# A change to a kernel

A Trainium2 kernel in raw Bass. Each change is traced through the code before it is run; then its result is given, and at the end why.

## The inputs

From the reference program:

~~~python
D_MODEL = 1024
BATCH = 1
SEQ = 256
DEPTH = 1
GRID_W = 64
CTX_LEN = 256
EPS = 1e-6
N_MOD = 6
D_HY = 512
HY_ORDER = 2
HY_BANDS = 16
HY_EMB = 1 + 2 * HY_BANDS
HY_FFN = 64
HY_DECAY_TARGET = 1e-2
HY_FAST_PCT = 0.3
HY_SLOW_PCT = 1.5
NA_HEADS = 8
HEAD_DIM = 64
D_NA = NA_HEADS * HEAD_DIM
WIN_ROWS = 8
WIN_COLS = 16
ROPE_THETA = 10000.0
NEG_INF = -1e30
PEER_HEADS = 8
PEER_N_KEYS = 128
PEER_N_EXPERTS = PEER_N_KEYS * PEER_N_KEYS
PEER_TOPK = 16
PEER_D_KEY = 256
PEER_D_HALF = PEER_D_KEY // 2
PEER_BLOCK = 128
COL_HY = 0
COL_Q = COL_HY + 3 * D_HY
COL_K = COL_Q + D_NA
COL_V = COL_K + D_NA
COL_G_HY = COL_V + D_NA
COL_G_NA = COL_G_HY + D_MODEL
N_PROJ = COL_G_NA + D_MODEL
DEPTH_2 = 2
N_HEADS = 8
HEAD_DIM_2 = 128
N_KV_HEADS = 2
Q_PER_KV = N_HEADS // N_KV_HEADS
ATTN_WIDTH = N_HEADS * HEAD_DIM_2
KV_WIDTH = N_KV_HEADS * HEAD_DIM_2
IDX_HEADS = 8
IDX_DIM = 64
TOPK_MAX = 256
Q_BLOCK = 128
ROPE_THETA_2 = 500000.0
ROPE_FRACTION = 4
SSD_EXPAND = 2
SSD_HEAD_DIM = 64
def setup_inputs(seed=0):
    out = dict(first_inputs(seed))
    for name, value in second_inputs(seed + 1).items():
        if name != "x":
            out[name + "_2"] = value
    return out
def setup_inputs(seed=0):
    import zlib
    import numpy as np
    out = dict(_drawn_inputs(seed))
    spreads = {}
    factors = {'q_norm_g': 5.428,
     'k_norm_g': 4.98,
     'na_rpb': 13.408,
     'ssd_conv_b_2': 4.934,
     'ssd_norm_w_2': 3.517,
     'ffn_conv_b_2': 5.364,
     'norm_final_w_2': 8.05,
     'hy_sin_freq': 3.373,
     'norm_ffn_w_2': 4.513}
    for name, (base, spread) in spreads.items():
        noise = np.random.default_rng([zlib.crc32(name.encode()), seed]).standard_normal(out[name].shape)
        drawn = base * np.exp(spread * noise) if base else spread * noise
        out[name] = jnp.asarray(drawn.astype(out[name].dtype))
    for name, factor in factors.items():
        out[name] = (out[name] * factor).astype(out[name].dtype)
    return out
~~~

## The kernel

This version passes the check below. Parts that the changes do not touch are left out, as marked.

~~~python
import math
from contextlib import ExitStack
import numpy as np
import concourse.bass as bass
from concourse import mybir
from concourse.alu_op_type import AluOpType as ALU
ACT = mybir.ActivationFunctionType
F32 = mybir.dt.float32
F32R = mybir.dt.float32r
I32 = mybir.dt.int32
U32 = mybir.dt.uint32
AX = mybir.AxisListType.X
P = 128
SEQ, D = 256, 1024
TT = SEQ // P
KD = D // P
# ... lines 17 to 19 left out
D_HY, NA_HEADS, HD = 512, 8, 64
# ... lines 21 to 27 left out
SSD_INNER, SSD_H, SSD_P, SSD_G, SSD_N = 2048, 32, 64, 4, 128
# ... lines 29 to 35 left out
BANKS = 8
# ... lines 37 to 40 left out
def chunked(w, nk, nn):
    K, N = w.shape
# ... lines 43 to 74 left out
def hyena_constants():
    L = SEQ
# ... lines 77 to 97 left out
    tt = np.linspace(0.0, 1.0, L, dtype=np.float32)[:, None]
# ... lines 99 to 113 left out
def lay_out(i):
# ... lines 115 to 129 left out
    small = lambda v: np.pad(v[:, None], ((0, P - v.shape[0]), (0, 0)))
# ... lines 131 to 189 left out
def psum_banks(order):
    bank, before, held, r = {}, {}, [0] * BANKS, 0
# ... lines 192 to 198 left out
        bank[(name, i)], before[(name, i)] = b, held[b]
        held[b] += 1
    return bank, before
def psum_order():
    g = []
    add = lambda name, n=1, first=0: g.extend((name, first + i) for i in range(n))
# ... lines 205 to 229 left out
    add("mix", 8), add("mT", 4), add("gb", 2), add("mT", 4, 4), add("wout", 4)
    add("hfT", KD)
    for q in range(4):
        for i in range(4):
            g.append(("pq", 4 * q + i))
            if 4 * q + i == 0:
                add("hfrow", 4)
        g.append(("ps", q))
    add("ps", 4, 4)
    add("gb2", 2)
# ... lines 240 to 252 stand in the diff
                g.extend([(L + "y", i - 1), (L + "yo", i - 1)])
            g.extend([(L + "gate", i), (L + "gate", i + 1), (L + "y", i)])
        i = SSD_G * TT
        g.extend([(L + "y", i - 1), (L + "yo", i - 1)])
        add(L + "pa", 4), add(L + "yT", 16), add(L + "ps", 2), add(L + "mT", 4), add(L + "ps", 2, 2)
        add(L + "mT", 4, 4), add(L + "wo", 4)
# ... lines 259 to 264 stand in the diff
LATE_AFTER = [("mix", 1), ("mix", 3), ("mix", 5), ("mix", 7)] + [("mT", KD - 1)] * 4
LATE_AT = [2, 4, 6, 8, 9, 10, 11, 12]
def weight_order(turn):
    w = []
    def rows(name, out, n, groups, k_parts=4, l=None, first=0, split=True, width=CHUNK):
        for j in range(n):
            a, b = groups(j)
            for k in range(k_parts):
                ends = k == k_parts - 1
                w.append((name, l, first + j * k_parts + k, width, turn[(out, b)] + 1 if ends else turn[(out, a)],
# ... lines 275 to 297 left out
        L = f"L{l}."
# ... lines 299 to 315 left out
class Progress:
    def __init__(self, eng, steps):
        self.eng, self.steps, self.n, self.last = eng, steps, 0, None
    def done(self, ins):
        self.n += 1
        ins.then_inc(self.steps, 1)
        self.last = (self.steps, self.n)
    def reaches(self, ins, sem, value):
        ins.then_inc(sem, 1)
        self.last = (sem, value)
    def settle(self):
        self.eng.wait_ge(*self.last)
def build(nc, d, where, out):
    ctx = ExitStack()
    sb = lambda n, cols, rows=P, dt=F32: ctx.enter_context(nc.sbuf_tensor(n, [rows, cols], dt))
# ... lines 331 to 334 left out
    wplan = weight_order(turn)
    split_chunks = [c for c, w in enumerate(wplan) if w[6]]
    split_turn = {c: n for n, c in enumerate(split_chunks)}
# ... lines 338 to 351 left out
    dve_junk = sb("dve_junk", D)
    small = sb("small_values", 1024)
    ARENA = 24520
    arena = sb("arena", ARENA)
# ... lines 356 to 362 left out
    def area(at, *shape):
        n = int(np.prod(shape))
        assert at + n <= ARENA, (at, n)
        ap = arena[:, at:at + n]
        if len(shape) == 2:
            ap = ap.rearrange("p (a b) -> p a b", b=shape[1])
        if len(shape) == 3:
            ap = ap.rearrange("p (a b c) -> p a b c", b=shape[1], c=shape[2])
        return ap
    def sm(at, n):
        return small[:, at:at + n]
    ident, upto, ones, zeros = K("ident"), K("upto"), K("ones"), K("causal")[:, 0:P]
# ... lines 375 to 382 left out
    adt = sm(500, 64)
    acs_s, last_s = sm(564, 64), sm(628, 32)
    eacs, dstate = sm(724, 64), sm(788, 32)
    negA = sm(820, 32)
    lnw = sm(852, 4)
    gsum, gstd, ginv = sm(856, 8), sm(864, 8), sm(872, 8)
# ... lines 389 to 395 left out
    def S(name):
        if name not in sems:
            sems[name] = ctx.enter_context(nc.semaphore(name))
        return sems[name]
# ... lines 400 to 416 left out
    def used(c):
        if c in dot_turn:
            return S("ada_dots"), dot_turn[c] + 1
        return (psum_filled, wplan[c][4]) if wplan[c][5] else (weights_used, inner_turn[c] + 1)
    class SplitStream:
        def __init__(self, step):
            self.step, self.n = step, 0
        def before(self, n):
            while self.n < len(split_chunks):
                c = split_chunks[self.n]
                freed = [c - RING]
                if self.n >= SPLIT_RING:
                    freed.append(split_chunks[self.n - SPLIT_RING])
                if max(wplan[f][4] for f in freed) > n or (c >= second_block and n <= turn[("acc", 3)]):
# ... lines 431 to 437 stand in the diff
    def bank(name, i):
        return psum[:, bank_of[(name, i)], :]
    def wait_filled(eng, name, i):
        due(eng, name, i)
        eng.wait_ge(psum_filled, turn[(name, i)] + 1)
    def read_value(name, i):
        return bank_read[bank_of[(name, i)]], before_of[(name, i)] + 1
    def wait_read(eng, name, i):
        due(eng, name, i)
        eng.wait_ge(*read_value(name, i))
# ... lines 448 to 450 left out
    A_G = A_K + 5120
    A_R = A_G + 2048
# ... lines 453 to 464 left out
    G = area(A_G, 2, D)
# ... lines 466 to 482 left out
    qkv = area(A_R + 3072, TT, 1536)
# ... lines 484 to 553 left out
    dot_junk = [dve_junk[:], area(A_CTX + 16 + 2 * BATCH * P, D)]
    oh = area(A_CTX + 16 + 2 * BATCH * P + D, 2, 256)
    qkv2 = area(0, TT, 2048)
    small2 = area(4096, TT, 104)
    qkT = area(4352, 10, SEQ)
    qiT = area(6912, 5, SEQ)
    isc, iscw = area(8192, TT, SEQ), area(8704, TT, SEQ)
    kid = area(9216, TT, P)
    madd = area(9216, TT, SEQ)
    pr = area(9728, 8, SEQ)
    prT = area(11776, TT, D)
    AT_AT = KD
# ... lines 566 to 576 stand in the diff
        return acs_rows[l:l + 1, first:first + 4 * P].to_broadcast([P, 4 * P])
    st = area(12032, 4, 512)
    zs = area(14080, TT, SSD_INNER)
    xbcT = area(18176, 24, SEQ)
# ... lines 581 to 589 left out
    def index_heads(b_):
        if b_ < 2:
            return 0, P, list(range(b_, IDX_HEADS, 2))
        first = 4 * ((b_ - 2) // 2) + b_ % 2
# ... lines 594 to 606 left out
    def _(sp):
        for c, (name, l, i, n, *_) in enumerate(wplan):
# ... lines 609 to 615 left out
            if c >= RING:
                if c - RING in split_turn:
                    sp.wait_ge(*low_done(split_turn[c - RING]))
# ... lines 619 to 624 left out
    def _(pe):
        state = {"turn": 0, "chunk": 0}
        def open_(name, i, early=False):
            if not early:
                assert turn[(name, i)] == state["turn"], (name, i, order[state["turn"]])
                state["turn"] += 1
            if before_of[(name, i)]:
                pe.wait_ge(bank_read[bank_of[(name, i)]], before_of[(name, i)])
            return bank(name, i)
        def close(ins):
            ins.then_inc(psum_filled, 1)
# ... lines 636 to 647 left out
        def chunk_used(ins):
            assert not wplan[state["chunk"] - 1][5]
            ins.then_inc(weights_used, 1)
        mm = lambda o, a, b, start, stop: nc.tensor.matmul(o, a, b, start=start, stop=stop, skip_group_check=True)
# ... lines 652 to 667 left out
        def columns_of_rows(name, l, outs, srcs, k_parts=4, nk=2, before=None, early=False,
                            ready=None):
            o = [open_(*g, early=early) for g in outs]
            for kp in range(k_parts):
                if before and kp == k_parts // 2:
                    before()
                if ready:
                    for k in range(nk * kp, nk * kp + nk):
                        ready(k)
                w = take(name, l)
                for n, g in enumerate(outs):
                    m = rows_mm(o[n], srcs[n] + nk * kp, nk, g[1] % 2, w, 512, kp == 0, kp == k_parts - 1)
                    if kp == k_parts - 1:
                        close(m)
                if kp < k_parts - 1:
                    chunk_used(m)
            if early:
                state["turn"] += len(outs)
# ... lines 686 to 691 left out
        def transposes(name, i, srcs):
            o = open_(name, i)
            for j, s in enumerate(srcs):
                n = s.shape[0]
                m = nc.tensor.transpose(o[0:s.shape[-1], j * n:(j + 1) * n], s, ident[0:n, 0:n])
            close(m)
# ... lines 698 to 761 left out
        for m_ in range(12):
# ... lines 763 to 862 left out
        columns_of_rows("w_out", None, [("wout", 0), ("wout", 1)], [0, 0], early=True,
                        before=lambda: merged_turned("mT", merged, 1, 2), ready=lambda k: wait_read(pe, "mT", k))
        columns_of_rows("w_out", None, [("wout", 2), ("wout", 3)], [0, 0])
        pe.wait_ge(S("tile_scaled"), 2)
# ... lines 867 to 873 left out
        for q_ in range(4):
            for m_ in range(4 * q_, 4 * q_ + 4):
                feature_mm("w_pq", None, "pq", m_, None if m_ else lambda k: pe.wait_ge(S("modulated_lo"), 2 * KD + k + 1))
# ... lines 877 to 885 left out
        for q_ in range(4):
            key_scores(1, q_)
        gate_rows("gb2", 24, 2)
        for t in range(TT):
# ... lines 890 to 899 left out
            for half in range(2):
                close(mm(acc[half][:, 0:8], zeros, ident[:, 0:8], False, True))
        for l in range(LAYERS):
            L = f"L{l}."
            pe.wait_ge(*((S("tile_scaled"), 6) if l else (S("scaled"), 2)))
            for k in range(KD):
                transposes(L + "hT", k, [xs[:, t, tile(k)] for t in range(TT)])
            for c in range(4):
                columns_of_rows("w2_qkv", l, [(L + "qkv", 2 * c), (L + "qkv", 2 * c + 1)], [0, 0],
                                ready=None if c else lambda k: wait_read(pe, L + "hT", k))
            w = take("w2_small", l)
            for t in range(TT):
# ... lines 912 to 923 stand in the diff
                t, n_keys, heads_b = index_heads(b_)
                per = len(heads_b)
                o = open_(L + "is", b_)
                for j, h in enumerate(heads_b):
                    s_ = slice(64 * (h % 2), 64 * (h % 2) + 64)
# ... lines 929 to 936 stand in the diff
                    o = open_(L + "s", 2 * t + b_)
                    for j in range(per):
                        h = b_ * per + j
# ... lines 940 to 950 stand in the diff
                    o = open_(L + "o", 2 * t + c)
                    for kt in range(t + 1):
                        m = mm(o, qkv2[:, kt, 1280 + c * P:1280 + (c + 1) * P], prT[:, kt, 512 * c:512 * c + 512],
                               kt == 0, kt == t)
                    close(m)
            z_columns(0)
            for h in range(10):
                wait_read(pe, L + "qT", h)
            scores(0)
# ... lines 960 to 979 stand in the diff
                for g in range(4):
# ... lines 981 to 989 stand in the diff
                o = open_(L + "y", i)
                for h in range(HPG):
                    m = mm(o[:, SSD_P * h:SSD_P * (h + 1)], Lm[:, i % 2, tile(h)],
                           Xdt[:, c, 512 * g + SSD_P * h:512 * g + SSD_P * (h + 1)], h == 0, h == HPG - 1)
                close(m)
                if c:
                    wait_read(pe, L + "st", g)
# ... lines 997 to 1011 stand in the diff
            columns_of_rows("w2_ps", l, [(L + "ps", 2), (L + "ps", 3)], [0, 0], 8, early=True,
                            before=lambda: merged_turned(L + "mT", merged2, 0, 3 + 2 * l))
            columns_of_rows("w2_o", l, [(L + "wo", 0), (L + "wo", 1)], [0, 0], early=True,
                            before=lambda: merged_turned(L + "mT", merged2, 1, 4 + 2 * l),
                            ready=lambda k: wait_read(pe, L + "mT", k))
            columns_of_rows("w2_o", l, [(L + "wo", 2), (L + "wo", 3)], [0, 0])
            pe.wait_ge(S("tile_scaled"), 4 + 4 * l)
            for k in range(KD):
                transposes(L + "fT", k, [xs[:, t, tile(k)] for t in range(TT)])
            down = [open_(L + "dn", n, early=True) for n in range(4)]
# ... lines 1022 to 1046 left out
    def _(act):
        a = Progress(act, S("scalar_steps"))
        A = nc.scalar.activation
# ... lines 1050 to 1053 left out
        def weights_high(n, c):
            act.wait_ge(weights_in[c % RING], 16 * (c // RING + 1))
            if n >= SPLIT_RING:
                act.wait_ge(*used(split_chunks[n - SPLIT_RING]))
# ... lines 1058 to 1061 left out
        streams[id(act)] = SplitStream(weights_high)
# ... lines 1063 to 1065 left out
        def read_out(name, i, out_, in_, func=ACT.Copy, **kw):
            wait_filled(act, name, i)
            a.reaches(A(out_, in_, func, **kw), *read_value(name, i))
# ... lines 1069 to 1141 left out
        for m_ in range(12):
            wait_filled(act, "zhy", m_)
            a.reaches(A(zcT[:, m_, :], bank("zhy", m_)[:, 0:SEQ], ACT.Identity, bias=hy_bias[:, m_:m_ + 1],
                        scale=V("cw", 12 + m_)), S("hy_first_tap"), m_ + 1)
# ... lines 1146 to 1178 left out
        for h in range(NA_HEADS + 1):
            if h < NA_HEADS:
                for t in range(TT):
                    due(act, "nas", 2 * h + t)
# ... lines 1183 to 1185 left out
                    read_out("nas", 2 * h + t, nap[h % 2][:, t, :], bank("nas", 2 * h + t), ACT.Exp,
                             bias=amax[:, 2 * h + t:2 * h + t + 1],
                             accum_out=asum[:, 2 * h + t:2 * h + t + 1])
            if h == 0:
                act.wait_ge(S("c_row_in"), 16)
# ... lines 1191 to 1206 stand in the diff
            read_out("hfrow", n, xs[:, n // 2, 512 * (n % 2):512 * (n % 2) + 512], bank("hfrow", n))
        def key_scores_out(i):
            read_out("ps", i, scr[:, 4 * i:4 * i + 4, :], bank("ps", i).rearrange("p (a b) -> p a b", b=P))
        for q_ in range(4):
            for m_ in (4 * q_ + 1, 4 * q_ + 3):
                read_out("pq", m_, pqT[:, m_, :], bank("pq", m_)[:, 0:SEQ])
            key_scores_out(q_)
        for q_ in range(4, 8):
            key_scores_out(q_)
        for n in range(2):
            read_out("gb2", n, G[:, 1, 512 * n:512 * n + 512], bank("gb2", n))
# ... lines 1218 to 1222 left out
        for q, (n0, n1) in enumerate(batches):
            cols_q = slice(n0 % TOPK, (n1 - 1) % TOPK + 1)
            act.wait_ge(S("pair_dot"), n1)
# ... lines 1226 to 1243 left out
        for l in range(LAYERS):
            L = f"L{l}."
            due(act, L + "hT", 0)
            if l == 0:
                for half in range(2):
                    act.wait_ge(S("x_updated"), 3 + half)
                    hs = slice(512 * half, 512 * half + 512)
                    a.done(A(xs[:, 1, hs], x[:, 1, hs], ACT.Square, accum_out=ss[:, 1 + 2 * half:2 + 2 * half]))
                    a.settle()
                    if half == 0:
                        a.done(A(mean_half[:, 1:2], ss[:, 1:2], ACT.Identity, scale=1.0 / D, bias=K("epscol")))
                a.reaches(A(std[:, 1:2], ss[:, 3:4], ACT.Sqrt, scale=1.0 / D, bias=mean_half[:, 1:2]), S("std_ready"), 2)
            scaled_high(L + "hT", KD, f"mixw{l}")
            for n in range(8):
                read_out(L + "qkv", n, qkv2[:, n % 2, 512 * (n // 2):512 * (n // 2) + 512], bank(L + "qkv", n))
            for t in range(TT):
                read_out(L + "small", t, small2[:, t, :], bank(L + "small", t)[:, 0:104])
            act.wait_ge(S("rows_in"), 48)
            for m_ in range(24):
# ... lines 1263 to 1272 stand in the diff
            act.wait_ge(S("dt_abs"), l + 1)
            a.done(A(u64, u64, ACT.Exp, scale=-1.0))
# ... lines 1275 to 1284 stand in the diff
                act.sem_inc(S("exp2"), 1)
            def attended_out(t):
                if t:
                    for c in range(KVH):
                        wait_filled(act, L + "o", c)
                for b_ in range(2 * t + 2):
                    kt, half = b_ // 2, b_ % 2
                    read_out(L + "p", 2 * t + b_, prT[:, kt, 512 * half:512 * half + 512], bank(L + "p", 2 * t + b_))
                for c in range(KVH):
                    read_high(L + "o", 2 * t + c, a_hi[:, AT_AT + 4 * c:AT_AT + 4 * c + 4, t * P:(t + 1) * P],
# ... lines 1295 to 1316 stand in the diff
                    read_out(L + "X", 4 * t + q_, X[:, t, 512 * q_:512 * q_ + 512], bank(L + "X", 4 * t + q_))
            read_out(L + "Brow", 0, Brow, bank(L + "Brow", 0))
            act.wait_ge(S("acs_stored"), 16 * (l + 1))
# ... lines 1320 to 1327 stand in the diff
                    wait_filled(act, L + "y", i - 2)
                for half in range(2):
                    rows = dve_junk[:, 512 * half:512 * half + 512]
                    act.wait_ge(S(f"decay_rows_in{half}"), 16 * (8 * l + i + 1))
                    for j in range(4):
                        h = 32 * c + g * HPG + 4 * half + j
                        a.done(A(Lm[:, i % 2, (4 * half + j) * P:(4 * half + j + 1) * P], rows[:, j * P:(j + 1) * P],
                                 ACT.Relu, bias=acs_s[:, h:h + 1], scale=-1.0))
# ... lines 1336 to 1355 stand in the diff
            def glu_high(c):
                for m_ in range(2):
                    i = 2 * c + m_
                    act.wait_ge(S("glu_value"), FT * l + i + 1)
                    a.reaches(A(a_hi[:, GLU_AT + i % GLU_RING, :], conv_o[:, c % 2 * 4 + 2 + m_, :], ACT.Copy),
# ... lines 1361 to 1380 left out
    def _(dve):
        v = Progress(dve, S("vector_steps"))
        T = nc.vector
# ... lines 1384 to 1390 left out
        streams[id(dve)] = SplitStream(weights_low)
        def readv(name, i, ins):
            v.reaches(ins, *read_value(name, i))
        def norm_scale(n, srcs, dsts):
# ... lines 1395 to 1398 left out
            for i, (s_, o) in enumerate(zip(srcs, dsts)):
                ins = T.tensor_scalar(o, s_, rinv[:, i:i + 1], None, ALU.mult)
# ... lines 1401 to 1409 left out
                         S("tile_scaled"), 2 * n + t + 1)
# ... lines 1411 to 1438 left out
        def read_low(name, i, hi, lo, in_, scale=None):
            wait_filled(dve, name, i)
            dve.wait_ge(S("read_high"), hi_turn[(name, i)] + 1)
            if scale is None:
                ins = T.tensor_tensor(lo, in_, hi.bitcast(F32), ALU.subtract)
            else:
                ins = T.scalar_tensor_tensor(out=lo, in0=in_, scalar=scale, in1=hi.bitcast(F32), op0=ALU.mult,
                                             op1=ALU.subtract)
            readv(name, i, ins)
        def tt(o, a_, b_, op):
            v.done(T.tensor_tensor(o, a_, b_, op))
# ... lines 1450 to 1464 left out
        v.done(T.tensor_tensor(hy_bias, hy_bias, V("cb", 0, 12), ALU.add))
# ... lines 1466 to 1489 left out
        for t in range(TT):
            for part in range(2):
                g_ = qk_g[:, HD * part:HD * part + HD]
# ... lines 1493 to 1551 left out
        for m_ in range(12):
# ... lines 1553 to 1716 left out
        early = ADA_DOTS - LATE_DOTS
# ... lines 1718 to 1721 left out
        v.reaches(T.scalar_tensor_tensor(out=mod_a[:, 2, :], in0=ada_col[:, 16:24], scalar=1.0, in1=V("g2n", 0, 8),
                                        op0=ALU.add, op1=ALU.mult), S("ada_cols"), 1)
        dve.wait_ge(S("sig_ready"), 8)
        for n in range(8):
# ... lines 1726 to 1731 left out
            else:
                readv("mix", n, T.tensor_tensor(sg, bank("mix", n), sg, ALU.mult))
                v.settle()
                ins = T.tensor_tensor(mg, mg, sg, ALU.add)
                if t:
                    v.reaches(ins, S("merged"), half + 1)
                else:
                    v.done(ins)
# ... lines 1740 to 1742 left out
            late_dot("mT", k)
        v.settle()
        for n in range(4):
# ... lines 1746 to 1757 stand in the diff
            wait_filled(dve, "hfrow", n)
            readv("hfrow", n, T.tensor_copy(xs[:, n // 2, 512 * (n % 2):512 * (n % 2) + 512], bank("hfrow", n)))
        def passed():
# ... lines 1761 to 1778 left out
        bc = lambda ap, ax, shape: ap.unsqueeze(ax).to_broadcast(shape)
# ... lines 1780 to 1810 left out
        def weigh(q):
            n0, n1 = batches[q]
# ... lines 1813 to 1844 left out
        for g in range(heads_n):
            t = g // PEER_HEADS
            steps = pick(g + 2) if g + 2 < heads_n else iter(())
            for j in range(TOPK):
# ... lines 1849 to 1852 left out
                v.reaches(T.tensor_tensor_reduce(out=dot_junk[n % 2], in0=pair(n)[:, 0:D], in1=xs[:, t, :], scale=1.0,
                                                scalar=0.0, op0=ALU.mult, op1=ALU.add,
                                                accum_out=pdot[:, j:j + 1]), S("pair_dot"), n + 1)
# ... lines 1856 to 1890 left out
        def conv_in(name, i, o, wcol, bcol, taps, stride, col):
# ... lines 1892 to 1894 left out
            for j in range(1, taps):
                v.settle()
                ins = T.scalar_tensor_tensor(out=o[:, j:SEQ], in0=ps[:, 0:SEQ - j],
# ... lines 1898 to 1903 left out
        for l in range(LAYERS):
# ... lines 1905 to 1911 left out
            for n in range(8):
                wait_read(dve, L + "qkv", n)
            for t in range(TT):
                wait_read(dve, L + "small", t)
# ... lines 1916 to 1924 left out
            dve.sem_inc(S("roped"), 1)
# ... lines 1926 to 1935 left out
            def index_scores(t):
# ... lines 1937 to 1939 left out
                for h in range(IDX_HEADS):
# ... lines 1941 to 1944 left out
                    ins = T.scalar_tensor_tensor(out=sc, in0=bank(L + "is", b_)[:, at * n_keys:(at + 1) * n_keys],
# ... lines 1946 to 2027 left out
            wait_filled(dve, L + "acs", 0)
            v.done(T.tensor_copy(acs_s, bank(L + "acs", 0)[:, 0:64]))
            v.settle()
            readv(L + "acs", 0, T.tensor_tensor(last_s, bank(L + "acs", 0)[:, 64:96], acs_s[:, 0:32], ALU.subtract))
            v.settle()
            dve.sem_inc(S("acs_ready"), 1)
            probabilities(1)
            attended_low(1)
            h32 = lambda ap: ap.rearrange("p (h e) -> p h e", e=SSD_P)
            for t in range(TT):
                for q_ in range(4):
                    wait_read(dve, L + "X", 4 * t + q_)
# ... lines 2040 to 2043 left out
                if t == 0:
                    dve.wait_ge(S("acs_exp"), l + 1)
                    v.reaches(T.tensor_tensor(h32(Xdec), h32(Xdt[:, 0, :]), bc(dstate, 2, [P, 32, SSD_P]), ALU.mult),
                             S("xdec_ready"), l + 1)
            for c in range(TT):
                wait_filled(dve, L + "cb", c)
                readv(L + "cb", c, T.tensor_tensor(cb[:, 4 * c:4 * c + 4, :],
                                                   bank(L + "cb", c).rearrange("p (g q) -> p g q", q=P),
                                                   bc(upto, 1, [P, 4, P]), ALU.mult))
            v.settle()
            def ssd_y(i):
                g, c = i // TT, i % TT
                xv = X[:, c, 512 * g:512 * g + 512]
                wait_filled(dve, L + "y", i)
# ... lines 2058 to 2070 stand in the diff
                lm = Lm[:, i % 2, :].rearrange("p (h q) -> p h q", q=P)
                v.reaches(T.tensor_tensor(lm, lm, bc(cb[:, 4 * c + g, :], 1, [P, HPG, P]), ALU.mult),
                         S("decay_ready"), 8 * l + i + 1)
                if i == 0:
                    for t in range(TT):
                        tt(h32(X[:, t, :]), h32(X[:, t, :]), bc(dskip[:, 32 * l:32 * l + 32], 2, [P, 32, SSD_P]), ALU.mult)
                    v.settle()
# ... lines 2078 to 2101 stand in the diff
                name, src, m_ = ("pa", 0, n) if n < 4 else ("ps", 1, n - 4)
                c, t = m_ // 2, m_ % 2
                if n == 4:
                    scaled_low(L + "yT", range(16), f"snw{l}")
# ... lines 2106 to 2108 left out
                if src == 0:
                    readv(L + name, m_, T.tensor_tensor(mg, bank(L + name, m_), sg, ALU.mult))
                else:
                    readv(L + name, m_, T.tensor_tensor(sg, bank(L + name, m_), sg, ALU.mult))
                    v.settle()
                    ins = T.tensor_tensor(mg, mg, sg, ALU.add)
# ... lines 2115 to 2120 left out
            def residual(name, halves):
                for i in halves:
                    c, t = i // 2, i % 2
                    wait_filled(dve, name, i)
                    xv = x[:, t, 512 * c:512 * c + 512]
# ... lines 2126 to 2136 left out
            for c in range(FT // 2):
                for m_ in range(4):
# ... lines 2139 to 2142 left out
                    for j in (1, 2):
                        ins = T.scalar_tensor_tensor(out=o[:, j:SEQ], in0=ps[:, 0:SEQ - j],
# ... lines 2145 to 2166 left out
        for t in range(TT):
            dve.wait_ge(S("tile_std"), 4 * LAYERS + t + 1)
            v.done(T.reciprocal(rinv[:, t:t + 1], std[:, t:t + 1]))
# ... lines 2170 to 2173 left out
    def _(pool):
        wait_filled(pool, "ada", 1)
        pool.dma_start(xc, d["ctx"].rearrange("p (a b) -> p a b", b=D)).then_inc(S("ctx_in"), 16)
        pool.dma_start(qk_g, row_b("qk_g", 0, 2 * HD)).then_inc(S("qk_g_in"), 16)
        def weights_low(n, c):
            if low_turn[n][0] != "pool":
# ... lines 2180 to 2185 stand in the diff
            half = width // 2
            nc.gpsimd.tensor_tensor(w_lo[:, r, 0:half], wring[:, c % RING, 0:half],
                                    w_hi[:, r, 0:half].bitcast(F32), ALU.subtract)
            nc.gpsimd.tensor_tensor(w_lo[:, r, half:width], wring[:, c % RING, half:width],
                                    w_hi[:, r, half:width].bitcast(F32), ALU.subtract).then_inc(lo_ready, 1)
        streams[id(pool)] = SplitStream(weights_low)
# ... lines 2192 to 2196 left out
        for h in range(NA_HEADS):
            if h == 1:
                wait_filled(pool, "naT", 7)
                pool.dma_start(dve_junk[:], row_b("c_row", 0, D)).then_inc(S("c_row_in"), 16)
# ... lines 2201 to 2213 left out
        pool.wait_ge(*low_done(split_turn[last]))
# ... lines 2215 to 2248 left out
~~~

## The check

Each version is built for the chip and then run in the instruction-level simulator with its race detector on. The run must end, and the outputs must be finite and agree with the reference within bounds. A version can fail by a data race, a semaphore race, a deadlock, NaN or inf, wrong values, a read of memory that it has not written, or a refusal by the build. The simulator fills memory that was never written with NaN and refuses most reads of bytes that still belong to an earlier tile. The race detector takes semaphore waits and drains, with what follows from them, as order. Queue order serves between TensorE's matmuls and transposes, except in the row-tile case below; on another engine it does not order a compute instruction's write after an earlier compute instruction's read, whatever the distance. It also counts as data races, when nothing orders them, two engines on one PSUM bank and 32-partition quadrant, reads included; two matmuls from different row tiles of one tiling mode into one bank and quadrant; and two Pool instructions in which different Q7 cores both read or both write the same 16 partitions, the cores being counted from each operand's start partition. A wait on an engine's compute instruction covers its earlier compute instructions. Most reads of SBUF or PSUM bytes last written under another tensor's name are refused, padding included.

## Change 1, to the kernel above

~~~diff
--- before.py
+++ after.py
@@ -240,13 +240,17 @@
     add("acc", 4)
     for l in range(LAYERS):
         L = f"L{l}."
-        add(L + "hT", KD), add(L + "qkv", 8), add(L + "small", 2), add(L + "xbc", 24)
-        add(L + "qT", 10), add(L + "qiT", 5), add(L + "is", 6)
+        add(L + "hT", KD), add(L + "qkv", 8), add(L + "small", 2), add(L + "xbc", TURN_AFTER)
+        for m in range(TURN_AFTER, 24):
+            g.append((L + "xbc", m))
+            h = m - TURN_AFTER
+            g.append((L + "qT", h) if h < 10 else (L + "qiT", h - 10))
+        add(L + "is", 6)
         add(L + "z", 2), add(L + "s", 2), add(L + "z", 2, 2)
         add(L + "p", 2), add(L + "o", 2), add(L + "s", 4, 2)
-        add(L + "z", 2, 4), add(L + "acs"), add(L + "z", 2, 6), add(L + "acsT")
-        add(L + "p", 4, 2), add(L + "o", 2, 2)
-        add(L + "X", 8), add(L + "Brow", 1), add(L + "cb", 2)
+        add(L + "acs"), add(L + "z", 2, 4), add(L + "acsT"), add(L + "z", 2, 6)
+        add(L + "p", 4, 2), add(L + "X", 4), add(L + "o", 2, 2), add(L + "X", 4, 4)
+        add(L + "Brow", 1), add(L + "cb", 2)
         add(L + "st", 4)
         for i in range(0, SSD_G * TT, 2):
             if i:
@@ -259,6 +263,7 @@
         add(L + "fT", KD), add(L + "up", 2 * FT)
         g.extend((L + "dn", i) for i in DOWN_ORDER)
     return g
+TURN_AFTER = 9
 DOWN_ORDER = (0, 2, 1, 3)
 FILTER_ORDER = [4 * t + 2 * o + j for o in range(2) for t in range(TT) for j in range(2)]
 ADA_FIRST, ADA_DOTS, DOTS_PER_HEAD, LATE_DOTS = 4, 32, 3, 8
@@ -431,7 +436,14 @@
                     break
                 self.step(self.n, c)
                 self.n += 1
+        def upto(self, c):
+            while self.n <= split_turn[c]:
+                self.step(self.n, split_chunks[self.n])
+                self.n += 1
     streams = {}
+    chunk_at = {w[:3]: c for c, w in enumerate(wplan)}
+    def weights_upto(eng, name, l, i):
+        streams[id(eng)].upto(chunk_at[(name, l, i)])
     def due(eng, name, i):
         if id(eng) in streams:
             streams[id(eng)].before(turn[(name, i)])
@@ -566,11 +578,10 @@
     X = area(0, TT, SSD_INNER)
     Xdt = area(4352, TT, SSD_INNER)
     Brow = area(8448, 512)
-    Xdec = area(8960, SSD_INNER)
+    Xdec = area(12032, SSD_INNER)
     Lm = area(8960, 2, D)
     cb = area(11008, 8, P)
     acsT = area(24320, P)[0:64, :]
-    yo_part = Brow
     acs_rows = nc.dram_tensor("acs_rows", (LAYERS, 64 * P), F32).ap()
     def decay_rows(l, i, half):
         first = (32 * (i % TT) + HPG * (i // TT) + 4 * half) * P
@@ -912,12 +923,14 @@
                 close(rows_mm(open_(L + "small", t)[:, 0:104], 0, KD, t, w, 104))
             for m_ in range(24):
                 feature_mm("w2_xbc", l, L + "xbc", m_)
-            pe.wait_ge(S("roped"), l + 1)
-            for h in range(10):
-                transposes(L + "qT", h, [qkv2[:, t, tile(h)] for t in range(TT)])
-            for h in range(5):
-                transposes(L + "qiT", h, [kid[:, t, :] if h == 4 else qkv2[:, t, 1536 + h * P:1536 + (h + 1) * P]
-                                          for t in range(TT)])
+                h = m_ - TURN_AFTER
+                if h == 0:
+                    pe.wait_ge(S("roped"), l + 1)
+                if 0 <= h < 10:
+                    transposes(L + "qT", h, [qkv2[:, t, tile(h)] for t in range(TT)])
+                elif h >= 10:
+                    transposes(L + "qiT", h - 10, [kid[:, t, :] if h == 14 else
+                                                   qkv2[:, t, 1536 + (h - 10) * P:1536 + (h - 9) * P] for t in range(TT)])
             for h in range(5):
                 wait_read(pe, L + "qiT", h)
             for b_ in range(6):
@@ -929,8 +942,9 @@
                     m = mm(o[:, j * n_keys:(j + 1) * n_keys], qiT[s_, h // 2, tile(t)], qiT[s_, 4, 0:n_keys],
                            j == 0, j == per - 1)
                 close(m)
-            def z_columns(c):
-                columns_of_rows("w2_z", l, [(L + "z", 2 * c), (L + "z", 2 * c + 1)], [0, 0])
+            def z_columns(c, before=None):
+                columns_of_rows("w2_z", l, [(L + "z", 2 * c), (L + "z", 2 * c + 1)], [0, 0], early=before is not None,
+                                before=before)
             def scores(t):
                 n_keys, per = (P, 4) if t == 0 else (SEQ, 2)
                 for b_ in range(8 // per):
@@ -940,11 +954,16 @@
                         m = mm(o[:, j * n_keys:(j + 1) * n_keys], qkT[:, h, tile(t)], qkT[:, 8 + h // 4, 0:n_keys],
                                j == 0, j == per - 1)
                     close(m)
+            def branch_rows(n0, n1):
+                for n in range(n0, n1):
+                    transposes(L + "X", n, [xbcT[:, 4 * (n % 4) + j, tile(n // 4)] for j in range(4)])
             def attended(t):
                 pe.wait_ge(S("prob2"), TT * l + t + 1)
                 for b_ in range(2 * t + 2):
                     kt, half = b_ // 2, b_ % 2
                     transposes(L + "p", 2 * t + b_, [pr[:, 4 * half + j, tile(kt)] for j in range(4)])
+                if t:
+                    branch_rows(0, 4)
                 for b_ in range(2 * t + 2):
                     wait_read(pe, L + "p", 2 * t + b_)
                 for c in range(KVH):
@@ -960,20 +979,20 @@
             z_columns(1)
             attended(0)
             scores(1)
-            z_columns(2)
-            pe.wait_ge(S("adt_ready"), l + 1)
-            o = open_(L + "acs", 0)
-            for c in range(TT):
-                mm(o[:, 32 * c:32 * c + 32], upto, adt[:, 32 * c:32 * c + 32], c == 0, False)
-            close(mm(o[:, 64:96], ones, adt[:, 0:32], False, True))
-            z_columns(3)
-            pe.wait_ge(S("acs_ready"), l + 1)
-            transposes(L + "acsT", 0, [acs_s])
+            def decay_sums():
+                pe.wait_ge(S("adt_ready"), l + 1)
+                o = open_(L + "acs", 0)
+                for c in range(TT):
+                    mm(o[:, 32 * c:32 * c + 32], upto, adt[:, 32 * c:32 * c + 32], c == 0, False)
+                close(mm(o[:, 64:96], ones, adt[:, 0:32], False, True))
+            def decay_turned():
+                pe.wait_ge(S("acs_ready"), l + 1)
+                transposes(L + "acsT", 0, [acs_s])
+            z_columns(2, decay_sums)
+            z_columns(3, decay_turned)
+            pe.wait_ge(S("xbc_ready"), 24 * l + 24)
             attended(1)
-            pe.wait_ge(S("xbc_ready"), 24 * l + 24)
-            for t in range(TT):
-                for q_ in range(4):
-                    transposes(L + "X", 4 * t + q_, [xbcT[:, 4 * q_ + j, tile(t)] for j in range(4)])
+            branch_rows(4, 8)
             transposes(L + "Brow", 0, [xbcT[:, 16 + g, tile(0)] for g in range(4)])
             for c in range(TT):
                 o = open_(L + "cb", c)
@@ -981,9 +1000,10 @@
                     m = mm(o[:, tile(g)], xbcT[:, 16 + g, tile(c)], xbcT[:, 20 + g, tile(c)], g == 0, g == 3)
                 close(m)
             wait_read(pe, L + "Brow", 0)
-            pe.wait_ge(S("xdec_ready"), l + 1)
-            for g in range(4):
-                close(mm(open_(L + "st", g), Brow[:, tile(g)], Xdec[:, 512 * g:512 * g + 512], True, True))
+            def states():
+                pe.wait_ge(S("xdec_ready"), l + 1)
+                for g in range(4):
+                    close(mm(open_(L + "st", g), Brow[:, tile(g)], Xdec[:, 512 * g:512 * g + 512], True, True))
             def ssd_out(i):
                 g, c = i // TT, i % TT
                 pe.wait_ge(S("decay_ready"), 8 * l + i + 1)
@@ -997,15 +1017,15 @@
                     close(mm(open_(L + "yo", i), xbcT[:, 20 + g, tile(c)], st[:, g, :], True, True))
             for i in range(0, SSD_G * TT, 2):
                 columns_of_rows("w2_g", l, [(L + "gate", i), (L + "gate", i + 1)], [0, 0], early=True,
-                                before=(lambda n=i - 1: ssd_out(n)) if i else None)
+                                before=(lambda n=i - 1: ssd_out(n)) if i else states)
                 ssd_out(i)
             ssd_out(SSD_G * TT - 1)
             for t in range(TT * KVH):
                 wait_read(pe, L + "o", t)
             for c in range(2):
                 columns_of_rows("w2_pa", l, [(L + "pa", 2 * c), (L + "pa", 2 * c + 1)], [AT_AT] * 2)
-            pe.wait_ge(S("y_ready"), l + 1)
             for m_ in range(16):
+                pe.wait_ge(S("y_ready"), 4 * l + m_ // 4 + 1)
                 transposes(L + "yT", m_, [X[:, t, tile(m_)] for t in range(TT)])
             columns_of_rows("w2_ps", l, [(L + "ps", 0), (L + "ps", 1)], [0, 0], 8,
                             ready=lambda k: wait_read(pe, L + "yT", k))
@@ -1191,16 +1211,21 @@
                 a.reaches(A(dve_junk[:], dve_junk[:], ACT.Silu), S("c_row_ready"), 1)
             if h >= 1:
                 na_turned(h - 1)
+        weights_upto(act, "w_hy_out", None, 3)
         for n in range(8):
             wait_read(act, "gate", n)
             a.reaches(A(sig(n), sig(n), ACT.Sigmoid), S("sig_ready"), n + 1)
+            if n in (3, 5, 7):
+                weights_upto(act, "w_na_out", None, (n - 3) // 2)
         for k in range(KD):
+            if k == KD // 2:
+                weights_upto(act, "w_out", None, 3)
             read_high("mT", k, a_hi[:, k, :], bank("mT", k)[:, 0:SEQ])
         for n in range(2):
             read_out("gb", n, G[:, 0, 512 * n:512 * n + 512], bank("gb", n))
         def first_half(i):
             due(act, "wout", i)
-            act.wait_ge(S("x_part"), i + 1)
+            wait_read(act, "wout", i)
         norm_tiles(0, range(4), first_half)
         queries_high()
         for n in range(1, 4, 2):
@@ -1263,10 +1288,11 @@
                 due(act, L + "xbc", m_)
                 act.wait_ge(S("xconv"), 24 * l + m_ + 1)
                 a.reaches(A(xbcT[:, m_, :], xbcT[:, m_, :], ACT.Silu), S("xbc_ready"), 24 * l + m_ + 1)
-            for h in range(10):
-                read_out(L + "qT", h, qkT[:, h, :], bank(L + "qT", h)[:, 0:SEQ])
-            for h in range(5):
-                read_out(L + "qiT", h, qiT[:, h, :], bank(L + "qiT", h)[:, 0:SEQ])
+                h = m_ - TURN_AFTER
+                if 0 <= h < 10:
+                    read_out(L + "qT", h, qkT[:, h, :], bank(L + "qT", h)[:, 0:SEQ])
+                elif h >= 10:
+                    read_out(L + "qiT", h - 10, qiT[:, h - 10, :], bank(L + "qiT", h - 10)[:, 0:SEQ])
             for b_ in range(6):
                 wait_filled(act, L + "is", b_)
                 a.reaches(A(bank(L + "is", b_), bank(L + "is", b_), ACT.Relu), S("relued"), 6 * l + b_ + 1)
@@ -1275,10 +1301,12 @@
             a.reaches(A(negA, alog[:, 32 * l:32 * l + 32], ACT.Exp), S("dt_exp"), l + 1)
             def z_out(n):
                 read_out(L + "z", n, zs[:, n % 2, 512 * (n // 2):512 * (n // 2) + 512], bank(L + "z", n), ACT.Silu)
-            def exponentials(t):
+            def exponentials(t, first):
                 n_keys = P * (t + 1)
                 act.wait_ge(S("max2"), TT * l + t + 1)
                 for h in range(H2):
+                    if h in (2, 5):
+                        weights_upto(act, "w2_z", l, first + (h == 5))
                     a.done(A(pr[:, h, 0:n_keys], pr[:, h, 0:n_keys], ACT.Exp, bias=amax2[:, h:h + 1],
                              accum_out=asum2[:, h:h + 1]))
                 a.settle()
@@ -1295,22 +1323,27 @@
                               bank(L + "o", 2 * t + c).rearrange("p (h q) -> p h q", q=P))
             z_out(0)
             z_out(1)
-            exponentials(0)
+            weights_upto(act, "w2_z", l, 8)
+            exponentials(0, 9)
             z_out(2)
             z_out(3)
+            weights_upto(act, "w2_z", l, 11)
             attended_out(0)
-            due(act, L + "z", 4)
-            exponentials(1)
-            z_out(4)
-            z_out(5)
+            weights_upto(act, "w2_z", l, 13)
+            exponentials(1, 14)
             act.wait_ge(S("acs_ready"), l + 1)
             a.done(A(eacs, acs_s, ACT.Exp))
             a.reaches(A(dstate, last_s, ACT.Exp), S("acs_exp"), l + 1)
-            z_out(6)
-            z_out(7)
+            z_out(4)
+            z_out(5)
+            weights_upto(act, "w2_g", l, 1)
             read_out(L + "acsT", 0, acsT, bank(L + "acsT", 0)[0:64, 0:P])
             a.settle()
             act.dma_start(acs_rows[l].rearrange("(a b) -> a b", b=P), acsT).then_inc(S("acs_stored"), 16)
+            weights_upto(act, "w2_g", l, 2)
+            z_out(6)
+            z_out(7)
+            weights_upto(act, "w2_g", l, 3)
             attended_out(1)
             for t in range(TT):
                 for q_ in range(4):
@@ -1320,8 +1353,6 @@
             for half in range(2):
                 act.dma_start(dve_junk[:, 512 * half:512 * half + 512], decay_rows(l, 0, half)
                               ).then_inc(S(f"decay_rows_in{half}"), 16)
-            for g in range(4):
-                read_out(L + "st", g, st[:, g, :], bank(L + "st", g))
             for i in range(SSD_G * TT):
                 g, c = i // TT, i % TT
                 if i >= 2:
@@ -1336,20 +1367,40 @@
                     a.settle()
                     if i < SSD_G * TT - 1:
                         act.dma_start(rows, decay_rows(l, i + 1, half)).then_inc(S(f"decay_rows_in{half}"), 16)
+                    if i:
+                        ahead = 2 * i + 2 + half
+                        weights_upto(act, *(("w2_g", l, ahead) if ahead < 16 else ("w2_pa", l, ahead - 16)))
                 a.reaches(A(Lm[:, i % 2, :], Lm[:, i % 2, :], ACT.Exp, scale=-1.0), S("decay_exp"), 8 * l + i + 1)
+                for g_ in range(SSD_G if i == 0 else 0):
+                    read_out(L + "st", g_, st[:, g_, :], bank(L + "st", g_))
                 for n in (i - 1, i) if c else ():
                     read_out(L + "gate", n, sig2[:, n % 2, 512 * (n // 2):512 * (n // 2) + 512], bank(L + "gate", n),
                              ACT.Sigmoid)
-            due(act, L + "pa", 0)
-            act.wait_ge(S("yz_ready"), l + 1)
-            for t in range(TT):
-                for g in range(SSD_G):
-                    a.done(A(Lm[:, g // 2, g % 2 * 512:g % 2 * 512 + 512], X[:, t, 512 * g:512 * g + 512], ACT.Square,
-                             accum_out=gsum[:, 4 * t + g:4 * t + g + 1]))
-                a.settle()
+            weights_upto(act, "w2_pa", l, 4)
+            for i in range(SSD_G * TT):
+                g, t = i // TT, i % TT
+                act.wait_ge(S("yz_ready"), 8 * l + i + 1)
+                ins = A(Lm[:, 0, 512 * t:512 * t + 512], X[:, t, 512 * g:512 * g + 512], ACT.Square,
+                        accum_out=gsum[:, 4 * t + g:4 * t + g + 1])
+                a.done(ins)
+                if t:
+                    a.settle()
+            weights_upto(act, "w2_pa", l, 5)
             a.reaches(A(gstd, gsum, ACT.Sqrt, scale=1.0 / 512, bias=K("epscol")), S("gstd_ready"), l + 1)
+            act.wait_ge(S("ginv_ready"), l + 1)
+            for g in range(SSD_G):
+                for t in range(TT):
+                    xg = X[:, t, 512 * g:512 * g + 512]
+                    ins = A(xg, xg, ACT.Copy, scale=ginv[:, 4 * t + g:4 * t + g + 1])
+                    if t == 0:
+                        a.done(ins)
+                a.reaches(ins, S("y_ready"), 4 * l + g + 1)
+                if g < 2:
+                    weights_upto(act, "w2_pa", l, 6 + g)
             scaled_high(L + "yT", 16, f"snw{l}")
             for k in range(KD):
+                if k % 4 == 0:
+                    weights_upto(act, *(("w2_o", l, 4) if k else ("w2_ps", l, 14)))
                 read_high(L + "mT", k, a_hi[:, k, :], bank(L + "mT", k)[:, 0:SEQ])
             norm_tiles(1 + 2 * l, range(4), lambda i: wait_read(act, L + "wo", i))
             scaled_high(L + "fT", KD, f"ffnw{l}")
@@ -1746,12 +1797,11 @@
             c, t = n // 2, n % 2
             wait_filled(dve, "wout", n)
             wait_read(dve, "gb", c)
-            tmp = dve_junk[:, 512 * (n % 2):512 * (n % 2) + 512]
-            readv("wout", n, T.tensor_tensor(tmp, bank("wout", n), G[:, 0, 512 * c:512 * c + 512], ALU.mult))
+            tmp = bank("wout", n)
+            tt(tmp, tmp, G[:, 0, 512 * c:512 * c + 512], ALU.mult)
             v.settle()
             xv = x[:, t, 512 * c:512 * c + 512]
-            ins = T.tensor_tensor(xv, xv, tmp, ALU.add)
-            v.reaches(ins, S("x_part"), n + 1)
+            readv("wout", n, T.tensor_tensor(xv, xv, tmp, ALU.add))
         tiles_scaled(0)
         queries_in()
         for n in range(0, 4, 2):
@@ -2058,13 +2108,14 @@
                 readv(L + "y", i, T.tensor_tensor(xv, xv, bank(L + "y", i), ALU.add))
                 if c:
                     wait_filled(dve, L + "yo", i)
-                    tmp = yo_part
-                    readv(L + "yo", i, T.tensor_tensor(
-                        h32(tmp), h32(bank(L + "yo", i)),
-                        bc(eacs[:, 32 * c + 8 * g:32 * c + 8 * g + 8], 2, [P, 8, SSD_P]), ALU.mult))
+                    tmp = bank(L + "yo", i)
+                    tt(h32(tmp), h32(tmp), bc(eacs[:, 32 * c + 8 * g:32 * c + 8 * g + 8], 2, [P, 8, SSD_P]), ALU.mult)
                     v.settle()
-                    tt(xv, xv, tmp, ALU.add)
-                v.settle()
+                    readv(L + "yo", i, T.tensor_tensor(xv, xv, tmp, ALU.add))
+                v.settle()
+                v.reaches(T.tensor_tensor(xv, xv, zs[:, c, 512 * g:512 * g + 512], ALU.mult), S("yz_ready"), 8 * l + i + 1)
+            for n in range(8):
+                wait_read(dve, L + "z", n)
             for i in range(SSD_G * TT):
                 g, c = i // TT, i % TT
                 dve.wait_ge(S("decay_exp"), 8 * l + i + 1)
@@ -2078,24 +2129,8 @@
                 if i:
                     ssd_y(i - 1)
             ssd_y(SSD_G * TT - 1)
-            for n in range(8):
-                wait_read(dve, L + "z", n)
-            for t in range(TT):
-                ins = T.tensor_tensor(X[:, t, :], X[:, t, :], zs[:, t, :], ALU.mult)
-                if t == 0:
-                    v.done(ins)
-                else:
-                    v.reaches(ins, S("yz_ready"), l + 1)
             dve.wait_ge(S("gstd_ready"), l + 1)
-            v.done(T.reciprocal(ginv, gstd))
-            v.settle()
-            for t in range(TT):
-                xg = X[:, t, :].rearrange("p (g e) -> p g e", e=512)
-                ins = T.tensor_tensor(xg, xg, bc(ginv[:, 4 * t:4 * t + 4], 2, [P, 4, 512]), ALU.mult)
-                if t == 0:
-                    v.done(ins)
-                else:
-                    v.reaches(ins, S("y_ready"), l + 1)
+            v.reaches(T.reciprocal(ginv, gstd), S("ginv_ready"), l + 1)
             for n in range(8):
                 wait_read(dve, L + "gate", n)
             for n in range(8):
@@ -2180,6 +2215,8 @@
                 return
             pool.wait_ge(hi_ready, n + 1)
             width, r = wplan[c][3], n % SPLIT_RING
+            if c == chunk_at[("w_pq", None, 1)]:
+                pool.wait_ge(S("tile_scaled"), 2)
             if second_block <= c < second_block + SPLIT_RING:
                 pool.wait_ge(S("pair_used"), split_freed((SPLIT_RING + r) * CHUNK))
                 pool.wait_ge(S("scaled"), 2)
~~~

### Trace

1. Hunks in order.
- `psum_order`: xbc 0–8 alone, then xbc m with qT or qiT; acs before z4, acsT before z6; X 0–3 before o 2–3.
- `upto`/`chunk_at`: forced stepping of the weight split stream.
- `Xdec` from 8960 to 12032; `yo_part` dropped.
- PE: interleaved transposes, `z_columns(c, before)`, `branch_rows`, `states` inside gate 0, `y_ready` in four steps.
- ACT: `weights_upto` calls, `wait_read` on wout, interleaved qT reads, later st reads, Squares per `yz_ready`, Copy scaled by `ginv`.
- DVE: wout and yo products in place in PSUM, z product inside `ssd_y`, `ginv_ready`.
- Pool: one wait on `tile_scaled`.

2. Does PE issue in the listed order? 24−9 = 15 = 10 qT + 5 qiT. At m_=9, PE issues xbc 9 then qT 0; at m_=19, xbc 19 then qiT 0; at m_=23, qiT 4 with `kid`. The list says the same. `z_columns(2, decay_sums)` is early: acs takes its turn inside, then `state["turn"] += len(outs)` covers z4 and z5. `states` takes st 0–3 before gate 0 and 1, as listed. The assertion in `open_` holds.

3. Can the earlier `roped` wait lock? PE stops after xbc 8. DVE needs qkv and small read before rope, both earlier. Whether the xbc convolutions precede `roped` is in omitted lines (1905–1935). The increment `dve.sem_inc(S("roped"), 1)` stands after the qkv and small waits; the printed lines show no wait on xbc 9 before it. ACT at m_ waits for xconv m_, then qT m_−9, in PE's order. No printed cycle.

4. qT is written earlier, to 4352–6912, and qiT to 6912–8192. Each write waits for its transpose, which is after `roped`, so rope work is done. The previous layer's Xdt was read long before. No new overlap with xbcT (18176–24320).

5. `Xdec` is 12032–14080, exactly `st`, and overlaps `prT` (11776–13824). DVE writes Xdec after `attended_low(1)`, which consumes o 2 and 3, so prT has been read. ACT writes st slice g after `wait_filled` of st g, when the matmul reading Xdec slice g, the same bytes, is complete. All are under the name `arena`. Closed.

6. Lm (8960–11008) is now filled before st. Xdec is no longer there; the last used of the older owners, `pr`, was transposed before ACT's p reads. Closed by `read_out(L + "p", ...)`.

7. X 0–3 are transposed before o 2–3, but ACT writes X over qkv2 only after `read_high` of o 2 and 3, following the V reads. Taking banks round robin, for the allocator's lines are omitted: p 2–5 take s4, s5, acs, z4; X 0–3 take z5, acsT, z6, z7; o 2–3 reuse p 2–3. ACT reads z 4–7, then p, o, X. Every release precedes its need.

8. In-place PSUM: `tt(tmp, tmp, G..., ALU.mult)` has one PSUM input and an fp32 PSUM output, legal by the Trainium skill's PSUM page. `v.settle()` orders the second read; `bank_read` is incremented once, by the add into x. ACT's `wait_read(act, "wout", i)` therefore replaces `x_part`. For yo likewise, and `eacs` is covered by the earlier `acs_exp` wait.

9. Can `weights_upto` deadlock? SPLIT_RING is omitted. A value of 4 fits the pacing: g4, g5 follow the st reads, g8, g9 follow y1, and pa0, pa1 follow y5. Trials with 4:
- z8 needs z4 used: PE reaches it after scores(0), without exponentials(0). z11 needs z7, already filled by `z_out(3)`.
- z14, z15 need z10, z11, behind `decay_sums`; `adt_ready` must not need exp2 of t=1. DVE's acs wait stands before `probabilities(1)`, which fits.
- g1 needs z13, before `decay_turned`; g3 follows `z_out(7)`, so z15 is used.
- Middle, i=3: g8, g9 need g4, g5. Pool's low parts for g4–g7 need ACT's work up to i=2 only. ACT's i=2 waits for y0, given by decay_ready 1.
- Last, i=7: pa0, pa1 need g12, g13, before ssd_out(5). pa4 needs pa0 used, after ssd_out(7); ACT has published decay_exp 8 by then.
- mT: ps14 needs ps10, before the mT turn at ps12; o4 needs o0, which needs mT 0–1 read on both engines, and ACT has done 0–3.
No cycle follows. The value 4 is an inference.

10. Is the Square output safe? It writes `Lm[:, 0, ...]`, read last by the y6 matmuls. At i=0 ACT waits only `yz_ready` 8l+1, and its loop ended with y5 and gate 6–7, all before y6. The sole candidate is `weights_upto(act, "w2_pa", l, 4)`. With a split ring of 4 it waits for pa0 on `weights_used`, after ssd_out(7), and the check says such a wait covers earlier instructions. With 5 it would wait only for g15, and y6 could race. The tight pacing in step 9 favours 4; the definition is omitted, so this stays a risk. Reuse of the 512-wide halves at i+2 closes by `if t: a.settle()`.

11. z product: DVE settles after the add, and `wait_read(dve, L + "z", n)` for all eight is before the loop. X was multiplied by dskip at i=0 and settled. `yz_ready` rises 8l+1 to 8l+8.

12. Copy in place: ACT's Squares read X earlier; `gstd_ready` is incremented by the Sqrt, DVE then increments `ginv_ready`, and ACT waits for it, so the writes are ordered. Scale is a [P,1] operand, which the ScalarE page allows. `y_ready` 4l+g+1 falls on t=1 and covers t=0; PE waits 4l+m_//4+1, and m_//4 is the group. Closed.

13. The Pool wait: `tile_scaled` 2 comes after wout, whose w_out weights precede w_pq chunk 1 in the stream. No dependence back. The extra wait only delays Pool.

14. Weighed: the riskiest access is the Square's write to Lm slot 0, closed by the forced pa4 split if the ring is 4. Next is the chain of forced splits, with no cycle found. Nothing printed shows a certain fault, so the forecast is a pass, with a data race or a deadlock as the alternatives.

Verdict before the run: it passes the check (chance of passing: 70 in 100).

### Result

The version passed the check. It also gave the right result on a Trainium2 chip.

## Why change 1 passed

A near version failed with a data race:

~~~text
RaceCondition: Single-core race (core 0)
WRITE(arena) without proper synchronization with prior op WRITE(arena) which is DVE instruction #1738, but this WRITE is only synchronized with DVE instructions through #1734.
Prior Instruction I-18209 : DVE TensorTensor wait:S[acs_exp]>=1 out=[dt.float32@arena_set+8960:[[24520, 128], [1, 2048]]] in=[dt.float32@arena_set+4352:[[24520, 128], [1, 2048]], dt.float32@small_values_set+788:[[1024, 128], [1, 32], [0, 64]]] op=AluOpType.mult  update:S[xdec_ready]++1
[cut]
~~~

From that version to this one:

~~~diff
--- before.py
+++ after.py
@@ -579,5 +579,5 @@
     Xdt = area(4352, TT, SSD_INNER)
     Brow = area(8448, 512)
-    Xdec = area(8960, SSD_INNER)
+    Xdec = area(12032, SSD_INNER)
     Lm = area(8960, 2, D)
     cb = area(11008, 8, P)
~~~

The new place of `states` is where this could most easily break. It now runs inside gate 0, and ACT reads st only after the Lm work of i = 0. In the kernel before the change, ACT read st first: `read_out(L + "st", g, ...)` waits for a matmul that follows `xdec_ready`, so every Lm write came after Xdec had been written and used. That order is gone.

The near version kept `Xdec = area(8960, SSD_INNER)`, exactly the 2048 columns of `Lm = area(8960, 2, D)`. Its message names the DVE multiply with output at arena+8960 that updates `xdec_ready`, and a later write synchronized only through DVE #1734, short of #1738. The later writer is cut off; it is likely ACT's Relu into Lm for i = 0.

`Xdec = area(12032, SSD_INNER)` removes the overlap. The new bytes (12032 to 14080) are those of `st`, and there the order exists: ACT writes slice g after `wait_filled` of st g, whose matmul read Xdec slice g. They also overlap prT. DVE reaches the Xdec write after `wait_read(dve, L + "X", ...)`, and ACT reads X after `attended_out(1)`, hence after the o matmuls have read prT. The deciding rule comes from the check: two compute instructions that access the same SBUF bytes, at least one of them writing, need an order by waits or drains, with what follows from them.

The trace in hindsight. The forecast was right. Steps 5 and 6 decided it: Xdec now coincides with `st`, ordered by the matmul that reads it, and Lm is free of it. Step 3 is wrong in one detail: PE does not stop after xbc 8. `feature_mm("w2_xbc", l, L + "xbc", m_)` for m_ = 9 stands before `pe.wait_ge(S("roped"), l + 1)`, so PE waits after it has issued xbc 9. Its conclusion, no printed cycle, does not depend on this. Step 9 assumed a split ring of 4 and step 10 leaned on that value for the Square into Lm slot 0; its definition is left out. Step 7 took round-robin banks, and steps 3 and 13 rested on left-out lines. The result settles that no deadlock or Lm race was found in the run. It does not show the ring's size. The Square into Lm slot 0 was ranked riskiest, while the near run broke on Xdec against Lm.

To carry over. When a read-out that ran before a loop is moved into it, list the buffers whose reuse that wait protected. Here Lm shared its bytes with Xdec, so either another ordering or separate bytes had to replace it.
